# A change to a kernel

A Trainium2 kernel in raw Bass. Each change is traced through the code before it is run; then its result is given, and at the end why.

## The inputs

From the reference program:

~~~python
D_MODEL = 1024
BATCH = 1
SEQ = 256
DEPTH = 2
GRID_W = 64
CTX_LEN = 256
N_MIXERS = 4
EPS = 1e-6
ROPE_THETA = 10000.0
Q_BLOCK = 128
FNET_GROUPS = 8
FNET_GROUP_DIM = D_MODEL // FNET_GROUPS
DIFF_HEAD_DIM = 64
DIFF_HEADS = D_MODEL // (2 * DIFF_HEAD_DIM)
HGRN_EXPAND = 128
HGRN_HEADS = D_MODEL // HGRN_EXPAND
HGRN_HEAD_V = D_MODEL // HGRN_HEADS
HGRN_FORGET_DIM = HGRN_HEADS * HGRN_EXPAND
HGRN_CHUNK = 64
GQA_HEAD_DIM = 128
GQA_Q_HEADS = D_MODEL // GQA_HEAD_DIM
GQA_KV_HEADS = 2
GQA_GROUP = GQA_Q_HEADS // GQA_KV_HEADS
D_FF = -(-8 * D_MODEL // (3 * 256)) * 256
N_FNET_LAYERS = len(range(0, DEPTH, N_MIXERS))
N_DIFF_LAYERS = len(range(1, DEPTH, N_MIXERS))
N_HGRN_LAYERS = len(range(2, DEPTH, N_MIXERS))
N_GQA_LAYERS = len(range(3, DEPTH, N_MIXERS))
DEPTH_2 = 1
D_MIX = D_MODEL
D_LRU = D_MIX // 2
LRU_HEADS = 8
LRU_HEAD_DIM = D_LRU // LRU_HEADS
CONV_WIDTH = 4
LRU_C = 8.0
D_GLA = D_MIX - D_LRU
GLA_HEADS = 4
GLA_DV = D_GLA // GLA_HEADS
TOP_K = 2
def setup_inputs(seed=0):
    out = dict(first_inputs(seed))
    for name, value in second_inputs(seed + 1).items():
        if name != "x":
            out[name + "_2"] = value
    return out
def setup_inputs(seed=0):
    import zlib
    import numpy as np
    out = dict(_drawn_inputs(seed))
    spreads = {}
    factors = {'diff_q_gain': 3.458,
     'diff_k_gain': 4.78,
     'lru_br_2': 18.485,
     'lru_bi_2': 3.961,
     'gla_ba_2': 8.0,
     'b_coarse_2': 8.0,
     'b_fine_2': 8.0,
     'diff_subln_gain': 2.671}
    for name, (base, spread) in spreads.items():
        noise = np.random.default_rng([zlib.crc32(name.encode()), seed]).standard_normal(out[name].shape)
        drawn = base * np.exp(spread * noise) if base else spread * noise
        out[name] = __import__('jax').numpy.asarray(drawn.astype(out[name].dtype))
    for name, factor in factors.items():
        out[name] = (out[name] * factor).astype(out[name].dtype)
    return out
~~~

## The kernel

This version passes the check below. Parts that the changes do not touch are left out, as marked.

~~~python
import math
from contextlib import ExitStack
import numpy as np
import concourse.bass as bass
from concourse import mybir
F32 = mybir.dt.float32
F32R = mybir.dt.float32r
I32 = mybir.dt.int32
U32 = mybir.dt.uint32
ALU = mybir.AluOpType
ACT = mybir.ActivationFunctionType
AX = mybir.AxisListType.X
P = 128
D = 1024
KC = 8
# ... lines 16 to 19 left out
NE = 32
NP = NE // 2
EPS = 1e-6
LAM_INIT = 0.8 - 0.6 * math.exp(-0.3 * 1)
BW = 2048
# ... lines 25 to 73 left out
STREAM = [("ada", 0, 0, k) for k in range(6)]
FRONT = {0: [(0, 6), (0, 7)] + [(1, k) for k in range(5)], 1: [(1, k) for k in range(5, 8)], 2: [(2, k) for k in range(5)], 3: [(2, k) for k in range(5, 8)]}
_first = BLK["fin", 0, 0]
for _m, _t in enumerate(SPLIT):
    STREAM.append(_t)
    if 1 <= _m - _first <= 24:
        STREAM.append(("ada", 1) + divmod(_m - _first - 1, 8))
    if _t[0] == "fnet":
        STREAM += [("ada", 0, s, k) for s, k in FRONT.get(_t[1], ())]
    for _after, _s, _ks in ((("din", DIN[1]), 0, range(3)), (("din", DIN[2]), 0, (3,)), (("din", DIN[3]), 0, (4,)), (("din", DIN[4]), 0, (5,)),
# ... lines 84 to 86 left out
        if _t == _after:
            STREAM += [("ada", 2, _s, k) for k in _ks]
NPRE = len(STREAM)
MOE = []
for _p in range(NP + 1):
    if _p < NP:
# ... lines 93 to 95 left out
STREAM += MOE
PLACE = {t: n for n, t in enumerate(STREAM)}
NBLK = len(STREAM)
# ... lines 99 to 105 left out
class Signal:
    def __init__(self, sem, events):
        self.sem, self.value, self.count, self.total = sem, {}, 0, len(events)
# ... lines 109 to 111 left out
    def at(self, *name):
        return self.sem, self.value[name]
    def up(self, *name):
        self.count += 1
        assert self.value[name] == self.count, name
        return self.sem, 1
    def end(self):
        return self.sem, self.total
class Chain:
    def __init__(self, sem):
        self.sem, self.count = sem, 0
    def up(self):
        self.count += 1
        return self.sem, 1
    def now(self):
        return self.sem, self.count
def program(nc, wblk, cols_d, cons_d, small_d, wa2_d, xin_d, xnat_d, dft_d, rope_d, out_d):
    ctx = ExitStack()
    with ctx:
        def sb(name, shape, dt=F32):
            return ctx.enter_context(nc.sbuf_tensor(name, shape, dt))
        def sem(name):
            return ctx.enter_context(nc.semaphore(name))
        def signal(name, events):
            return Signal(sem(name), events)
# ... lines 137 to 199 left out
        hM = sb("hTm", [P, KC, L])
# ... lines 201 to 237 left out
            o = s * 48 + chunk6 * 8 + c
            return mod[:, layer, o:o + 1]
        eps = lcol[:, 60:61]
        ident, ones = con("ident"), con("ones")
        LAT, CX = (0, L), (L, L2)
        NORM_N = (L2, L2, L2, L, L, L, L)
        NORM_SQ = (None, chunks(FHID[0]), part(att, 0, KC, L2), part(att, 2048, KC, L), narrow(FHID[1]), sq5, xg[:, 0, :, :])
        NORM_STREAMS = ((LAT, CX), (LAT, CX), (LAT, CX), (LAT,), (LAT,), (LAT,), (LAT,))
        NORM_MOD = ((0, 0), (0, 3), (1, 0), (1, 3), (2, 0), (2, 3), None)
        NORM_GAIN = (("ng", 0), ("ng", 8), ("ng", 16), ("ng", 24), ("gmix", 0), ("gffn", 0), ("gfin", 0))
        NORM_A = {}
        for r in range(6):
            for s in range(len(NORM_STREAMS[r])):
                o = 8 * len(NORM_A)
                NORM_A[r, s] = amod[:, o:o + 8]
        NORM_A[6, 0] = col("gfin", 0, 8)
        NORM_DST = (None, FH[0], AH, FH[1], XH, hM, hM)
        SUM_BANK = (None, 5, 3, 5, 3, 5, 4)
        s_ring = [sem(f"ring{i}_landed") for i in range(RING2)]
        s_cols, s_cons, s_x = sem("cols_landed"), sem("cons_landed"), sem("x_landed")
        s_dft, s_small, s_wa2, s_out = sem("dft_landed"), sem("small_landed"), sem("wa2_landed"), sem("out_stored")
        s_rope_in = sem("rope_landed")
        s_tile = [sem(f"tile{t}_landed") for t in range(4)]
        FILL = [14, 7, 8, 9, 10, 11, 12, 13] + [(NPRE + i) % RING for i in range(RING)] + [4, 5, 6]
        slots, landings, uses = {}, {}, {}
        for n in range(NBLK):
            i = n - NPRE
# ... lines 265 to 273 stand in the diff
                return small[:, NSM - 1024:NSM + 1024]
            return ring[:, slot, :] if slot < RING else ring2[:, slot - RING, :] if slot < 13 else flat(tmp)
        s_hi = signal("weights_high", [(m, h) for m in range(len(SPLIT)) for h in range(4)])
        s_lov = signal("weights_low_dve", [(m, h) for m in range(len(SPLIT)) for h in dve_quarters(m)])
        s_log = signal("weights_low_pool", [(m, h) for m in range(len(SPLIT)) for h in pool_quarters(m)])
        def quarter(m, h):
            n = width(SPLIT[m]) // 4
            r = slice(h * n, (h + 1) * n)
            return block_of(SPLIT[m])[:, r], whi[:, m % 2, r], wlo[:, m % 2, r]
        events = []
        for m, t in enumerate(SPLIT):
            if t[0] in ("fnet", "fin"):
                mine = [[t + (0,)], [t + (1,)]]
            elif t[0] == "fout":
                kn = 4 if t[3] < 5 else 2
                mine = [[t[:3] + (4 * t[3] + kk,)] for kk in range(kn)]
                if t[3] == 5:
                    mine[-1:] = [[("fend",) + t[1:3] + (q,)] for q in range(4)]
            elif t[0] == "din" and t[1] < 4:
                mine = [[t + (0,)]]
            elif t[0] == "din":
                mine = [[t + (0,)], [t + (1,)]]
            else:
                mine = [[t]]
            mine[-1].append(("done", m))
            events += mine
        s_wmm = signal("weight_products", events)
        s_cond = signal("conditions_ready", [("c0",), ("c2",)])
        s_zero = signal("cleared", [("cact",), ("eps",), ("pick",), ("lx",), ("sT",)])
        events = []
        for n, (layer, s) in enumerate(SETS):
            mine = [[("sum", n)]] if layer == 1 else [[(n, k)] for k in range(8)]
            mine[-1].append(("rows", n))
            events += mine
        s_adam = signal("ada_products", events)
        s_adv = signal("ada_weighted", [(n, k) for n in (3, 4, 5) for k in range(8)])
        s_arow = signal("ada_rows", [(n,) for n in range(9)])
        s_adat = signal("ada_columns", [(n,) for n in range(9)])
# ... lines 312 to 319 stand in the diff
        s_ny = signal("normed", triples)
        s_nh = signal("normed_high", [t for t in triples if t[0] < 6])
        s_nl = signal("normed_low", [t for t in triples if 1 <= t[0] < 5])
        s_xsum = signal("token_squares", [(t,) for t in range(4)])
        s_xroot = signal("token_roots", [(0,)])
        s_fs = signal("token_waves_scaled", [(t,) for t in range(4)])
        s_a0 = signal("fnet_scales", [(0,)])
        s_d1 = signal("dft_tokens", [(c,) for c in range(KC)])
        s_za = signal("spectrum_scaled_act", [(c,) for c in range(0, KC, 2)])
        s_zv = signal("spectrum_scaled_dve", [(c,) for c in range(1, KC, 2)])
        s_dc = signal("spectrum_shifted", [(c,) for c in range(KC)])
        s_d2 = signal("dft_channels", [(c,) for c in range(KC)])
        s_d2q = signal("dft_sines_kept", [(c,) for c in range(KC)])
        s_d2s = signal("dft_joined", [(c,) for c in range(KC)])
        s_d2h = signal("dft_high", [(c,) for c in range(KC)])
        s_d2l = signal("dft_low", [(c,) for c in range(KC)])
# ... lines 336 to 379 left out
        s_xv = signal("mixer_dve", [("wll",), ("lam",), ("glr",), ("rate",), ("z",), ("gs",), ("cv", 0), ("cv", 1), ("gq",), ("gk",), ("gb",), ("cv", 2), ("cv", 3),
                                    ("gv", 0), ("qd",), ("kd",), ("gv", 1), ("la",), ("st", 0), ("st", 1), ("st", 2), ("u0",), ("u",)]
                      + [("sc", t2, h) for t2 in range(2) for h in range(4)] + [("scan", c) for c in range(4)] + [("ll", c) for c in range(4)]
                      + [("gdiag",), ("gm", 0), ("ml", 0), ("gm", 1), ("ml", 1)])
        s_xg = signal("mixer_pool", [("ke",), ("gx",)] + [("y", c) for c in range(4)] + [("osq", 0), ("osq", 1)])
        s_mxx = signal("mixer_added", [(c,) for c in range(KC)])
        TURN = ((0, 0), (1, 0), (0, 1), (1, 1))
        s_a5 = signal("router_gains", [("gain",), ("rows",), ("const",), ("rstd",)])
        s_cr = signal("router_constant", [("cr",)])
        s_z = signal("tokens_scaled", [(c,) for c in range(KC)])
        s_lg = signal("router_logits", [("lg",)])
        s_htr = signal("tokens_turned", TURN)
        s_hth = signal("tokens_high", TURN)
        s_htl = signal("tokens_low", TURN)
        s_gexp = signal("group_exp", [(t2,) for t2 in range(2)])
        s_texp = signal("top_exp", [(t2,) for t2 in range(2)])
# ... lines 396 to 402 stand in the diff
        r_spp = signal("r_spread", [(p,) for p in range(NP)])
        r_sc = signal("r_scattered", [(p, half) for p in range(NP) for half in range(2)])
        r_sel = signal("r_selected", [(q,) for q in range(8)])
        r_gxv = signal("r_gathered_dve", [(q, j) for q in range(8) for j in (0, 2)])
        r_gxa = signal("r_gathered_act", [(q, j) for q in range(8) for j in (1, 3)])
        r_sil = signal("r_gates", [(p,) for p in range(NP)])
        r_hid = signal("r_hidden", [(p,) for p in range(NP)])
        r_hidT = signal("r_hidden_turned", [(p,) for p in range(NP)])
        r_gw = signal("r_weights", [(p,) for p in range(NP)])
        r_sw = signal("r_weights_turned", [(p,) for p in range(NP)])
        r_gs = signal("r_slot_weights", [(p,) for p in range(NP)])
        r_oh = signal("r_out_high", [(p, half) for p in range(NP) for half in range(2)])
        r_ol = signal("r_out_low", [(p, half) for p in range(NP) for half in range(2)])
        d_dg = signal("d_diagonals", [("dg",)])
        d_bc = signal("d_factors", [("bc",)])
        d_hy = signal("d_normed", [(c,) for c in range(KC)])
# ... lines 419 to 526 left out
        def expert_block(tag):
            return block_of(tag).rearrange("p (k c) -> p k c", k=4)
# ... lines 529 to 534 left out
        def sync(e):
# ... lines 536 to 541 left out
            def room(i):
# ... lines 543 to 545 left out
                elif FILL[i] < RING:
                    used(STREAM[NPRE - RING + i - 8])
                elif i == 1:
                    e.wait_ge(*s_xp.end())
                    e.wait_ge(*s_xa.end())
                    e.wait_ge(*s_xv.end())
                    e.wait_ge(*s_xg.end())
                elif FILL[i] == 4:
                    e.wait_ge(*s_mxx.end())
                    e.wait_ge(*s_htr.end())
            for t in range(4):
                e.dma_start(xnat[:, t, :], xnat_d[:, t, :]).then_inc(s_tile[t], 16)
            for n, tag in enumerate(STREAM):
                i = n - NPRE
                if i >= RING2:
                    e.wait_ge(*s_rel.at(*STREAM[n - RING2]))
                elif i >= 0:
                    room(i)
# ... lines 564 to 586 stand in the diff
                t = e.matmul(bank[SUM_BANK[r]][:, 0:n], ones, NORM_SQ[r][:, c, 0:n], start=c == 0, stop=c == KC - 1)
            if cs[-1] == KC - 1:
                t.then_inc(*s_sum.up(r))
        def pe(e):
            def warm(n, b):
                constants_only(e, n, b)
            def ada_rows(n, ks):
                layer, s = SETS[n]
                for k in ks:
                    tag = ("ada", layer, s, k)
                    w = block_of(tag)
                    e.wait_ge(*landed(tag))
                    if k == 0 and n:
                        e.wait_ge(*s_arow.at(n - 1))
                        if n == 1:
                            e.wait_ge(*s_mod.at(0, 1))
                    for g in range(4):
# ... lines 604 to 622 left out
            def router(cs):
                for c in cs:
                    e.wait_ge(*s_sqv.at(5, c))
# ... lines 626 to 713 left out
            def ffn(layer, around, after_chunk, after_block):
                n = FN[layer]
                H, hsp = FH[layer], FHSP[layer]
                last = len(NORM_STREAMS[2 * layer + 1]) - 1
# ... lines 718 to 722 left out
                for what, k in FIRST_PAIRS:
                    if first[what] is None:
                        first[what] = parts(("fin", layer, what), KC)
                    if what == 0:
                        e.wait_ge(*s_nl.at(2 * layer + 1, k, last))
# ... lines 728 to 751 left out
                for half in range(2):
                    for kb in range(6):
                        kn = 4 if kb < 5 else 2
                        ws = parts(("fout", layer, half, kb), kn)
                        for kk in range(kn):
                            k = 4 * kb + kk
                            e.wait_ge(*s_hpl.at(layer, half, k))
                            hp = [hsp[:, k % NSP[layer], x, 0:n] for x in range(2)]
                            for q in (2, 3, 0, 1) if k == 0 and half == 0 else range(4):
# ... lines 761 to 769 left out
                                t = mm3(bank[(4 * half + q) % 6][:, 0:n], [w[:, kk, q * P:(q + 1) * P] for w in ws], hp, k == 0, k == FC - 1)
# ... lines 771 to 823 left out
            def scores(j):
# ... lines 825 to 828 left out
                elif j >= 2:
                    e.wait_ge(*s_sexp.at(j - 2))
                for c in range(2):
                    pr = slice(64 * c, 64 * c + 64)
# ... lines 833 to 953 left out
            def project(n, ms=range(2)):
# ... lines 955 to 957 left out
                if n >= 3:
# ... lines 959 to 961 left out
                    elif before in (6, 7):
# ... lines 963 to 993 left out
            def states():
# ... lines 995 to 997 left out
                for n in range(3):
                    half = slice(64 * (n % 2), 64 * (n % 2) + 64)
# ... lines 1000 to 1004 left out
            def chunk_scores():
# ... lines 1006 to 1008 left out
                for t2 in range(2):
                    for h in range(4):
                        m, hh = h // 2, h % 2
                        pr = slice(64 * hh, 64 * hh + 64)
# ... lines 1013 to 1017 left out
            def heads(m):
                for hh in range(2):
                    h = 2 * m + hh
                    pr = slice(64 * hh, 64 * hh + 64)
# ... lines 1022 to 1043 left out
            def mixer_out(b, ks):
# ... lines 1045 to 1047 left out
                elif ks[0] == 0:
# ... lines 1049 to 1131 left out
            with e.Else():
                s_sum.count -= 1
                pe_dense(e)
                pe_sums(e, 6)
        def gather(e, q, j):
            e.wait_ge(*r_sel.at(q))
            if q == 0:
                e.wait_ge(*(s_htl.at(1, 0) if j < 2 else s_htl.end()))
            elif j % 2:
                e.wait_ge(*r_hidT.at(2 * (q - 1) + j // 2))
            else:
                e.wait_ge(*r_sw.at(2 * (q - 1) + j // 2))
            for i in range(2):
                c = 4 * (j // 2) + 2 * i + j % 2
                for n in range(4):
                    t = e.matmul(gather_bank(q, j)[:, i * 256:(i + 1) * 256], h2[n % 2][:, n // 2, c * P:(c + 1) * P], Gs[:, q % 2, n // 2, :],
                                 start=n == 0, stop=n == 3)
            t.then_inc(*r_gxp.up(q, j))
        def pe_routed(e):
# ... lines 1151 to 1159 stand in the diff
                            t.then_inc(*s_rel.up(*tags[i]))
            def gate_up(p):
                q, o = p // 2, 128 * (p % 2)
                lhs = lambda k, i: xg[:, q % 2, k, o + 64 * i:o + 64 * i + 64]
                if 1 <= p < 15:
                    e.wait_ge(*r_gxa.at((p + 1) // 2, 1 if p % 2 else 3))
                else:
                    e.wait_ge(*(r_hidT.at(14) if p else r_gxa.at(0, 1)))
                if p == 0:
                    e.wait_ge(*r_gxv.at(0, 0))
                side_by_side(bank[4], p, "eg", 0, 0, lhs, True, False)
                if p % 2 == 0:
                    e.wait_ge(*r_gxv.at(q, 2))
                if p == 0:
                    e.wait_ge(*r_gxa.at(0, 3))
                side_by_side(bank[4], p, "eg", 1, 4, lhs, False, True)
                if 1 <= p < 15:
                    e.wait_ge(*r_gxv.at((p + 1) // 2, 0 if p % 2 else 2))
                elif p:
# ... lines 1179 to 1186 left out
            def spread(p):
                e.wait_ge(*r_gw.at(p))
                for t2 in range(2):
                    t = e.transpose(bank[5][:, t2 * P:(t2 + 1) * P], Gw[:, p % 2, t2, :], ident)
                t.then_inc(*r_spp.up(p))
            def down(p):
                lhs = lambda k, i: hidT[:, p % 2, k, 64 * i:64 * i + 64]
                e.wait_ge(*r_hidT.at(p))
                for half in range(2):
                    if p:
                        e.wait_ge(*r_ol.at(p - 1, half))
                    side_by_side(bank[6 + half], p, "ed", half, 0, lhs, True, True)
            def scatter(p, half):
                e.wait_ge(*r_sw.at(p))
                for part_ in range(2):
                    e.wait_ge(*(r_ol if part_ else r_oh).at(p, half))
                    for c in range(4 * half, 4 * half + 4):
# ... lines 1204 to 1211 stand in the diff
                    gate_up(p)
                if p >= 2:
                    for half in range(2):
                        scatter(p - 2, half)
                if p < NP:
                    turn_h(p)
                    spread(p)
                if 1 <= p <= NP:
                    down(p - 1)
# ... lines 1221 to 1230 stand in the diff
            e.matmul(bank[7][:, 0:L], ones, rst[:, 0, 0:L], start=True, stop=True).then_inc(*d_bc.up("bc"))
            e.wait_ge(*d_hm.end())
            for t2 in range(2):
                e.transpose(bank[4][0:NE, t2 * P:(t2 + 1) * P], comb[:, t2, :], ident).then_inc(*d_ct.up(t2))
            def all_tokens(p, name):
                for kh in range(2):
                    for i in range(2):
                        tag = (name, 2 * p + i, kh)
                        w = expert_block(tag)
                        e.wait_ge(*landed(tag))
                        for kk in range(4):
                            for f in range(4):
                                if kh == 0 and kk == 0:
                                    x = 2 * p + i
                                    if name == "eg":
                                        e.wait_ge(*d_wbc.at(2 * p + 1))
                                        if p:
# ... lines 1248 to 1250 left out
                                t = e.matmul(bank[4 + 2 * i + f // 2][:, (f % 2) * L:(f % 2 + 1) * L], w[:, kk, f * P:(f + 1) * P],
                                             hM[:, 4 * kh + kk, 0:L], start=kh == 0 and kk == 0 and f % 2 == 0, stop=kh == 1 and kk == 3,
                                             skip_group_check=True)
                        t.then_inc(*s_rel.up(*tag))
            def up(p):
                for i in range(2):
                    x = 2 * p + i
                    e.wait_ge(*d_selv.at(x))
                    e.wait_ge(*d_cta.at("comb"))
                    if p:
                        e.wait_ge(*d_hid.at(2 * p - 2, 3))
                    e.matmul(bank[4 + i][:, 0:L], selb[0:NE, :], combT[0:NE, :], start=True, stop=True).then_inc(*d_selp.up(x))
                all_tokens(p, "eg")
                all_tokens(p, "eu")
            def down(p):
                for half in range(2):
                    for i in range(2):
                        x = 2 * p + i
                        tag = ("ed", x, half)
                        w = expert_block(tag)
                        e.wait_ge(*landed(tag))
                        for q in range(4):
                            for k in range(4):
                                if q == 0 and half == 0:
                                    e.wait_ge(*d_hw.at(x, k))
                                t = e.matmul(acc(4 * half + q), w[:, k, q * P:(q + 1) * P], hide[:, p % 2, i, k, :],
                                             start=p == 0 and i == 0 and q % 2 == 0 and k == 0, stop=p == NP - 1 and i == 1 and k == 3,
                                             skip_group_check=True)
                        t.then_inc(*s_rel.up(*tag))
            for p in range(NP + 1):
                if p < NP:
# ... lines 1282 to 1288 stand in the diff
                while at[0] < min(upto, 4 * len(SPLIT)):
                    m, h = divmod(at[0], 4)
                    at[0] += 1
                    w, hi, _ = quarter(m, h)
                    if h == 0:
                        e.wait_ge(*landed(SPLIT[m]))
                        if m >= 2:
                            e.wait_ge(*s_wmm.at("done", m - 2))
                    e.activation(hi, w, ACT.Copy).then_inc(*s_hi.up(m, h))
            def arow_of(i):
                e.wait_ge(*s_adam.at("rows", i))
                if i:
                    e.wait_ge(*s_adat.at(i - 1))
                e.activation(arow[:, :], bank[7][:, :], ACT.Copy).then_inc(*s_arow.up(i))
            def square(r, c, ready):
                n = NORM_N[r]
                ready(c)
                e.activation(NORM_SQ[r][:, c, 0:n], xT[:, c, 0:n], ACT.Square).then_inc(*s_sqa.up(r, c))
            def squares(r, ready, cs):
                for c in cs:
                    square(r, c, ready)
# ... lines 1310 to 1313 left out
            def high(r):
                layer, chunk6 = NORM_MOD[r]
                dst = NORM_DST[r] if r == 5 else NORM_DST[r][0]
                for c in range(KC):
                    for s, (a, b) in enumerate(NORM_STREAMS[r]):
                        if c == 0:
                            e.wait_ge(*modulated(layer, s, chunk6))
                        e.wait_ge(*s_ny.at(r, c, s))
# ... lines 1322 to 1333 left out
            e.wait_ge(*s_xsum.end())
# ... lines 1335 to 1360 left out
            for c in range(KC):
# ... lines 1362 to 1371 left out
                if c >= 4:
                    for a in {4: (0,), 5: (2,), 6: (), 7: (4, 6)}[c]:
                        square(1, a, lambda a: e.wait_ge(*s_fnx.at(a, 1)))
            def ffn(layer, ready, after_norm, after_fin, after_block):
# ... lines 1376 to 1378 left out
                def high_pair(half, k):
# ... lines 1380 to 1383 left out
                    elif half and before < FC - 1:
                        e.wait_ge(*s_wmm.at("fout", layer, 0, before))
                    elif half:
                        e.wait_ge(*s_wmm.at("fend", layer, 0, 3))
                    e.activation(hsp[:, k % nsp, 0, 0:n], hid[:, k, 0:n], ACT.Copy).then_inc(*s_hph.up(layer, half, k))
                if layer:
                    squares(3, ready, (6,))
# ... lines 1391 to 1407 left out
                for half in range(2):
                    pairs_done = 0 if half else nsp
                    for kb in range(6):
                        kn = 4 if kb < 5 else 2
                        m = BLK["fout", layer, half, kb]
                        for kk in range(kn):
                            while pairs_done < min(FC, 4 * kb + kk + nsp):
                                high_pair(half, pairs_done)
                                pairs_done += 1
                            split(4 * (m + 1) + (kk + 1) * (4 // kn))
                        after_block(6 * half + kb)
            def early2(j):
# ... lines 1420 to 1422 left out
                if j in (8, 9):
                    a = 2 * (j - 8)
                    e.wait_ge(*s_hpl.at(0, 1, a))
                    square(2, a, lambda c: e.wait_ge(*s_fx.at(0, c, 1)))
# ... lines 1427 to 1430 left out
            squares(2, lambda c: e.wait_ge(*s_fx.at(0, c, 1)), (4, 6))
# ... lines 1432 to 1507 left out
            for b in range(4):
                split(4 * (BLK["dout", b] + 2))
                if b:
                    square(3, 2 * b - 2, lambda c: e.wait_ge(*s_ax.at(c)))
            def early4(j):
                if j in (8, 9):
# ... lines 1514 to 1516 left out
                    square(4, a, lambda c: e.wait_ge(*s_fx.at(1, c, 0)))
            ffn(1, lambda c: e.wait_ge(*s_ax.at(c)), lambda: None, lambda p: arow_of(7) if p == 8 else None, early4)
            def project(n):
# ... lines 1520 to 1522 left out
                if b in (0, 1, 2, 3, 8, 9):
# ... lines 1524 to 1527 left out
                    elif b < 4:
# ... lines 1529 to 1533 left out
            squares(4, lambda c: e.wait_ge(*s_fx.at(1, c, 0)), (4, 6))
# ... lines 1535 to 1600 left out
            e.activation(rstd, bank[5][:, 128:144].rearrange("p (t x) -> p x t", x=8)[:, 0, :], ACT.Sqrt, bias=eps, scale=1.0 / D).then_inc(*s_root.up(5))
            e.wait_ge(*s_a5.at("rstd"))
            for t2, q in TURN:
                e.wait_ge(*s_htr.at(t2, q))
                src, r = bank[TURN_BANK[t2, q]][:, :], slice(q * 512, (q + 1) * 512)
                e.activation(h2[0][:, t2, r], src, ACT.Copy, scale=rstd[:, t2:t2 + 1]).then_inc(*s_hth.up(t2, q))
            for t2 in range(2):
                o = 128 * t2
                e.wait_ge(*s_rv.at("m1", t2))
                e.activation(tiny[:, o + 48:o + 52], tiny[:, o:o + 4], ACT.Exp, bias=tiny[:, o + 38:o + 39],
                             accum_out=tiny[:, o + 52:o + 53]).then_inc(*s_gexp.up(t2))
            for t2 in range(2):
                o = 128 * t2
                e.wait_ge(*s_rv.at("d", t2))
                e.activation(tiny[:, o + 93:o + 94], tiny[:, o + 92:o + 93], ACT.Exp).then_inc(*s_texp.up(t2))
            act_gathered(e, 0, 1)
            act_gathered(e, 0, 3)
# ... lines 1618 to 1630 stand in the diff
        def act_gathered(e, q, j):
            e.wait_ge(*r_gxp.at(q, j))
            for i, dst, src, shift in gathered_chunks(q, j):
                t = e.activation(dst, src, ACT.Identity, bias=shift)
            t.then_inc(*r_gxa.up(q, j))
        def act_routed(e):
            for p in range(NP + 1):
                q = p // 2
                if p < NP:
                    e.wait_ge(*s_rel.at("eg", 2 * p + 1, 1))
                    if p:
                        e.wait_ge(*r_hid.at(p - 1))
                    e.activation(sgb, bank[4][:, :], ACT.Silu).then_inc(*r_sil.up(p))
                    e.wait_ge(*r_trp.at(p))
                    if p >= 2:
                        e.wait_ge(*s_rel.at("ed", 2 * p - 3, 1))
                    e.activation(hidT[:, p % 2, :, :], bank[4][:, :].rearrange("p (k n) -> p k n", k=4), ACT.Copy).then_inc(*r_hidT.up(p))
                if 1 <= p <= NP:
                    e.wait_ge(*r_gs.at(p - 1))
                    for half in range(2):
                        e.wait_ge(*s_rel.at("ed", 2 * p - 1, half))
                        if p >= 2:
                            e.wait_ge(*r_sc.at(p - 2, half))
# ... lines 1654 to 1657 left out
        def act_dense(e):
            for c in range(KC):
                e.wait_ge(*d_hy.at(c))
                e.activation(hM[:, c, :], hM[:, c, :], ACT.Identity, bias=modcol(2, 0, 3, c)).then_inc(*d_hm.up(c))
            e.wait_ge(*d_ct.at(1))
            e.activation(combT[0:NE, :], bank[4][0:NE, 0:L], ACT.Copy).then_inc(*d_cta.up("comb"))
            for p in range(NP):
# ... lines 1665 to 1670 left out
                for i in range(2):
                    x = 2 * p + i
                    e.wait_ge(*s_rel.at("eg", 2 * p + 1, 1))
# ... lines 1674 to 1677 left out
        def pool(e):
# ... lines 1679 to 1686 left out
            def split(upto):
                while at[0] < min(upto, len(SPLIT)):
                    m = at[0]
                    at[0] += 1
                    for h in pool_quarters(m):
                        w, hi, lo = quarter(m, h)
# ... lines 1693 to 1736 left out
            e.wait_ge(*s_ny.at(4, KC - 1, 0))
# ... lines 1738 to 1761 left out
        own_v = Chain(sem("dve_own"))
# ... lines 1763 to 1779 left out
        def dve(e):
            at = [0]
            def split(upto):
                while at[0] < min(upto, 4 * len(SPLIT)):
                    m, h = divmod(at[0], 4)
                    at[0] += 1
                    if h in dve_quarters(m):
                        w, hi, lo = quarter(m, h)
# ... lines 1788 to 1797 left out
            def weigh(p, s):
                n, k = 3 + p // 8, p % 8
                tag = ("ada", 1, p // 8, k)
                w, c = block_of(tag), cact[:, 0, k, s:s + 1]
                if s == 0:
                    e.wait_ge(*landed(tag))
                    if k:
                        e.wait_ge(*s_adv.at(n, k - 1))
                    elif n > 3:
# ... lines 1807 to 1813 left out
            def square(r, c, ready):
                n = NORM_N[r]
                ready(c)
                e.tensor_tensor(NORM_SQ[r][:, c, 0:n], xT[:, c, 0:n], xT[:, c, 0:n], ALU.mult).then_inc(*s_sqv.up(r, c))
            def squares(r, ready, cs):
                for c in cs:
                    square(r, c, ready)
# ... lines 1821 to 1831 left out
            def normed(r):
# ... lines 1833 to 1844 left out
                for c in range(KC):
                    for s, (a, b) in enumerate(NORM_STREAMS[r]):
                        y = (hM if r == 6 else NORM_SQ[r])[:, c, a:b]
                        e.scalar_tensor_tensor(y, xT[:, c, a:b], NORM_A[r, s][:, c:c + 1], rst[:, 0, a:b], ALU.mult, ALU.mult).then_inc(*s_ny.up(r, c, s))
# ... lines 1849 to 1902 left out
            for c in range(KC):
# ... lines 1904 to 1906 left out
                for s in range(2):
                    r = slice(s * L, (s + 1) * L)
                    e.scalar_tensor_tensor(xT[:, c, r], tmp[:, c % 4, r], modcol(0, s, 2, c), xT[:, c, r], ALU.mult, ALU.add).then_inc(*s_fnx.up(c, s))
                if c % 2:
                    square(1, c, lambda c: e.wait_ge(*s_fnx.at(c, 1)))
            mods(2)
            def ffn(layer, ready, after_fin, after_k):
# ... lines 1914 to 1936 left out
                for half in range(2):
                    pairs_done = 2 if half else nsp
                    for kb in range(6):
                        kn = 4 if kb < 5 else 2
                        m = BLK["fout", layer, half, kb]
                        for kk in range(kn):
                            while pairs_done < min(FC, 4 * kb + kk + nsp):
                                low_pair(half, pairs_done)
                                pairs_done += 1
                            split(4 * (m + 1) + (kk + 1) * (4 // kn))
                            after_k(6 * half + kb, kk)
                        if kb == 5:
                            for q in range(4):
# ... lines 1950 to 1953 left out
                                for s in range(ns):
                                    r = slice(s * L, (s + 1) * L)
# ... lines 1956 to 1961 left out
            def ada_fout(j, kk):
                if j < 2 and kk % 2:
                    weigh(22 + j, kk // 2)
                if (j, kk) == (5, 0):
                    mods(5)
                if j in (8, 9) and kk == 3:
                    square(2, 2 * j - 15, lambda c: e.wait_ge(*s_fx.at(0, c, 1)))
# ... lines 1969 to 1971 left out
            squares(2, lambda c: e.wait_ge(*s_fx.at(0, c, 1)), (5, 7))
# ... lines 1973 to 2034 left out
            def sum_values(i):
                r = slice(8 * i, 8 * i + 8)
# ... lines 2037 to 2040 left out
            def scale_values(i):
                r = slice(8 * i, 8 * i + 8)
# ... lines 2043 to 2081 left out
            for b in range(4):
# ... lines 2083 to 2086 left out
                square(3, 2 * b + 1, lambda c: e.wait_ge(*s_ax.at(c)))
            def early4(j, kk):
                if j in (8, 9) and kk == 3:
                    square(4, 2 * j - 15, lambda c: e.wait_ge(*s_fx.at(1, c, 0)))
            ffn(1, None, lambda p, m: mods(7) if (p, m) == (10, 1) else None, early4)
            def project(n):
# ... lines 2093 to 2095 left out
                if b in (4, 5, 6, 7):
# ... lines 2097 to 2100 left out
                    elif b == 5:
# ... lines 2102 to 2116 left out
            squares(4, lambda c: e.wait_ge(*s_fx.at(1, c, 0)), (5, 7))
# ... lines 2118 to 2152 left out
            for m in range(8):
                o = slice(m * 64, (m + 1) * 64)
# ... lines 2155 to 2172 left out
            for n in range(3):
# ... lines 2174 to 2176 left out
                for m in range(2):
                    for hh in range(2):
                        pr = slice(64 * hh, 64 * hh + 64)
# ... lines 2180 to 2223 left out
            def low_heads(pr):
                o2 = slice(4 + 2 * pr, 6 + 2 * pr)
# ... lines 2226 to 2242 left out
            for b in range(4):
# ... lines 2244 to 2249 left out
                for m in range(2):
                    square(5, 2 * b + m, lambda c: e.wait_ge(*s_mxx.at(c)))
# ... lines 2252 to 2258 left out
            def tokens_low(q):
                for t2 in range(2):
                    r = slice(q * 512, (q + 1) * 512)
# ... lines 2262 to 2297 left out
            e.wait_ge(*s_htr.end())
# ... lines 2299 to 2308 left out
            tokens_low(1)
            e.tensor_scalar(lcol[:, 62:63], lcol[:, 61:62], float(SLOTS), None, ALU.is_gt).then_inc(*own_v.up())
            e.wait_ge(*own_v.now())
            e.tensor_copy(flag[:, :], lcol[:, 62:63]).then_inc(*s_rv.up("flag"))
            dve_gathered(e, 0, 0)
            dve_gathered(e, 0, 2)
            e.wait_ge(*s_texp.at(1))
            e.wait_ge(*s_gexp.at(1))
            own(e.tensor_scalar(cols_of(94), cols_of(93), 1.0, None, ALU.add))
            own(e.tensor_tensor(cols_of(94), cols_of(94), cols_of(52), ALU.mult))
            for t in range(2):
                own(e.reciprocal(col_of(t, 95), col_of(t, 94)))
            own(e.tensor_tensor(cols_of(96), cols_of(95), cols_of(93), ALU.mult))
            own(e.tensor_tensor(cols_of(100, 8), cols_of(74, 8), wide(95, 8), ALU.mult))
            own(e.tensor_tensor(cols_of(116, 8), cols_of(84, 8), wide(96, 8), ALU.mult))
            own(e.tensor_tensor(cols_of(100, 8), cols_of(100, 8), cols_of(116, 8), ALU.add))
# ... lines 2325 to 2347 stand in the diff
            for t2 in range(2):
                for i in range(4):
                    t = e.tensor_scalar(Gs[:, q % 2, t2, 64 * i:64 * i + 64], slot_row, rkm[:, t2, 4 * q + i:4 * q + i + 1], None, ALU.is_equal)
            t.then_inc(*r_sel.up(q))
        def dve_gathered(e, q, j):
            e.wait_ge(*r_gxp.at(q, j))
            for i, dst, src, shift in gathered_chunks(q, j):
                t = e.tensor_scalar(dst, src, shift, None, ALU.add)
            t.then_inc(*r_gxv.up(q, j))
        def dve_routed(e):
            def slot_weights(p):
                if p >= 2:
                    e.wait_ge(*r_spp.at(p - 2))
                for t2 in range(2):
                    for i in range(2):
                        x = 2 * p + i
# ... lines 2364 to 2367 left out
            for p in range(NP + 1):
                q = p // 2
                if p < NP:
# ... lines 2371 to 2373 left out
                    e.wait_ge(*s_rel.at("eu", 2 * p + 1, 1))
# ... lines 2375 to 2378 left out
                    if p >= 2:
                        e.wait_ge(*r_sc.at(p - 2, 1))
# ... lines 2381 to 2383 left out
                if p >= 1:
                    e.wait_ge(*r_gs.at(p - 1))
                    for half in range(2):
                        r = slice(half * 512, (half + 1) * 512)
                        e.wait_ge(*r_oh.at(p - 1, half))
                        if p >= 2:
                            e.wait_ge(*r_sc.at(p - 2, half))
# ... lines 2391 to 2394 left out
                if p + 1 < NP:
                    slot_weights(p + 1)
        def dve_dense(e):
# ... lines 2398 to 2401 left out
            for c in range(KC):
                e.scalar_tensor_tensor(hM[:, c, :], xT[:, c, 0:L], A5[:, c:c + 1], bank[7][:, 0:L], ALU.mult, ALU.mult).then_inc(*d_hy.up(c))
            def select(x):
                e.tensor_copy(selb[0:NE, :], ident[0:NE, x:x + 1].to_broadcast([NE, P])).then_inc(*d_selv.up(x))
            for p in range(NP):
# ... lines 2407 to 2411 left out
                for i in range(2):
                    x = 2 * p + i
                    e.wait_ge(*s_rel.at("eu", 2 * p + 1, 1))
                    if p >= 2:
                        e.wait_ge(*s_rel.at("ed", 2 * p - 3, 1))
# ... lines 2417 to 2467 left out
def kernel(**inputs):
# ... lines 2469 to 2472 left out
    shapes = {"wblk": (NBLK, P, BW), "cols": (P, NCOL), "cons": (P, NCON), "small": (P, NSM), "wa2": (16, 256),
# ... lines 2474 to 2476 left out
    program(nc, ap["wblk"], ap["cols"], ap["cons"], ap["small"], ap["wa2"], ap["xin"], ap["xnat"], ap["dft"], ap["rope"], out)
# ... lines 2478 to 2482 left out
    wblk = np.zeros((NBLK, P, BW), np.float32)
    for n, t in enumerate(STREAM):
        if t[0] == "ada":
            m = w["w_ada_2"][0] if t[1] == 2 else w["w_ada"][t[1]]
            wblk[n] = m[t[3] * P:(t[3] + 1) * P, t[2] * BW:(t[2] + 1) * BW]
        elif t[0] == "fin":
            b = t[2] // 2 + (t[2] % 2) * (DFF // 256)
            wblk[n] = colblock(w["ffn_w_in"][t[1]], b)
        elif t[0] == "fout":
            kn = 4 if t[3] < 5 else 2
            wblk[n, :, :kn * 512] = rowblock(w["ffn_w_out"][t[1]], t[3], kn, t[2])
        elif t[0] == "eg":
            wblk[n] = rowblock(w["w_gate_2"][0, t[1]], t[2], 4, 0)
        elif t[0] == "eu":
            wblk[n] = rowblock(w["w_up_2"][0, t[1]], t[2], 4, 0)
        elif t[0] == "ed":
            wblk[n] = rowblock(w["w_down_2"][0, t[1]], 0, 4, t[2])
        else:
            name = {"fnet": "fnet_w_out", "din": "diff_w_in", "dout": "diff_w_out", "win": "w_in_2", "wout": "w_out_2"}[t[0]]
            wblk[n] = colblock(w[name][0], t[1])
# ... lines 2503 to 2540 left out
    for name, src in (("wr", "lru_wr_2"), ("wi", "lru_wi_2")):
        a = np.zeros((P, 4, P), np.float32)
        for h in range(8):
            r = slice(64 * (h % 2), 64 * (h % 2) + 64)
# ... lines 2545 to 2550 left out
    arrays = {"in_wblk": wblk, "in_cols": cols, "in_cons": cons, "in_dft": dft, "in_rope": rope, "in_small": small,
# ... lines 2552 to 2555 left out
~~~

## The check

Each version is built for the chip and then run in the instruction-level simulator with its race detector on. The run must end, and the outputs must be finite and agree with the reference within bounds. A version can fail by a data race, a semaphore race, a deadlock, NaN or inf, wrong values, a read of memory that it has not written, or a refusal by the build. The simulator fills memory that was never written with NaN and refuses most reads of bytes that still belong to an earlier tile.

## Change 1, to the kernel above

~~~diff
--- before.py
+++ after.py
@@ -265,9 +265,9 @@
             slot = n % RING if i < 0 else FILL[i % RING2]
             uses[slot] = uses.get(slot, 0) + 1
             slots[n], landings[n] = slot, uses[slot]
-        def landed(tag):
+        def landed(tag, quarter=3):
             n = PLACE[tag]
-            return s_ring[slots[n]], 16 * landings[n]
+            return s_ring[slots[n]], 16 * (landings[n] + (quarter if n >= NBLK - 2 else 0))
         def block_of(tag):
             slot = slots[PLACE[tag]]
             if slot == 14:
@@ -312,8 +312,8 @@
         s_mod = signal("modulation", [(n, s) for n in range(9) for s in range(1 if n >= 6 else 2)])
         def modulated(layer, s, chunk6):
             return s_mod.at(3 * layer + chunk6 // 2, s)
-        s_sqa = signal("squares_act", [(r, c) for r in range(1, 5) for c in range(0, KC, 2)] + [(6, c) for c in range(KC)])
-        s_sqv = signal("squares_dve", [(r, c) for r in range(1, 5) for c in range(1, KC, 2)] + [(5, c) for c in range(KC)])
+        s_sqa = signal("squares_act", [(r, c) for r in range(1, 5) for c in range(0, KC, 2)] + [(6, c) for c in range(KC - 1)])
+        s_sqv = signal("squares_dve", [(r, c) for r in range(1, 5) for c in range(1, KC, 2)] + [(5, c) for c in range(KC)] + [(6, KC - 1)])
         s_sum = signal("sums", [(r,) for r in range(1, 7)])
         s_root = signal("roots", [(r,) for r in range(1, 7)])
         triples = [(r, c, s) for r in (1, 2, 3, 4, 6) for c in range(KC) for s in range(len(NORM_STREAMS[r]))]
@@ -396,7 +396,7 @@
         s_rv = signal("routing_dve", [[(name, 0), (name, 1)] for name in ("m1", "asg", "d")] + [("rkm",), ("flag",), [("comb", 0), ("comb", 1)]])
         s_rank = signal("ranks", [("rank",)])
         s_rel = signal("experts_used", MOE)
-        s_done = signal("experts_done", [(0,), (1,)])
+        s_done = signal("experts_done", [("all",)])
         s_fin = signal("final_added", [(c,) for c in range(KC)])
         r_gxp = signal("r_gathered", [(q, j) for q in range(8) for j in (1, 0, 3, 2)])
         r_trp = signal("r_turned", [(p,) for p in range(NP)])
@@ -564,23 +564,29 @@
                 elif n >= RING:
                     used(STREAM[n - RING])
                 w = width(tag)
-                e.dma_start(block_of(tag)[:, 0:w], wblk[n, :, 0:w]).then_inc(landed(tag)[0], 16)
+                if n < NBLK - 2:
+                    e.dma_start(block_of(tag)[:, 0:w], wblk[n, :, 0:w]).then_inc(landed(tag)[0], 16)
+                elif n == NBLK - 1:
+                    for kk in range(4):
+                        r = slice(512 * kk, 512 * kk + 512)
+                        for m in (n - 1, n):
+                            e.dma_start(block_of(STREAM[m])[:, r], wblk[m, :, r]).then_inc(landed(tag)[0] if m == n else landed(STREAM[m])[0], 16)
                 if n == 17:
                     e.dma_start(xT[:, :, :], xin_d).then_inc(s_x, 16)
                 if n == 30:
                     e.dma_start(small[:, 0:NSM], small_d).then_inc(s_small, 16)
                     e.dma_start(wa2[:, :], wa2_d).then_inc(s_wa2, 16)
-            for c in (0, 4):
-                e.wait_ge(*s_ny.at(6, c + 3, 0))
-                e.dma_start(out_d[:, c:c + 4, :], hM[:, c:c + 4, :]).then_inc(s_out, 16)
-            e.wait_ge(s_out, 32)
+            for c, n in ((0, 4), (4, 2), (6, 2)):
+                e.wait_ge(*s_ny.at(6, c + n - 1, 0))
+                e.dma_start(out_d[:, c:c + n, :], hM[:, c:c + n, :]).then_inc(s_out, 16)
+            e.wait_ge(s_out, 48)
         def constants_only(e, n, b):
             for _ in range(n):
                 e.matmul(bank[b][:, :], ones, cons[:, 0:512], start=True, stop=True)
         def pe_sums(e, r, cs=range(KC)):
             n = NORM_N[r]
             for c in cs:
-                if c % 2 and r < 6:
+                if (c % 2 if r < 6 else c == KC - 1):
                     e.wait_ge(*s_sqv.at(r, c))
                 else:
                     e.wait_ge(*s_sqa.at(r, c))
@@ -1151,9 +1157,10 @@
             def side_by_side(out, p, name, half, kcs, lhs, start, stop):
                 tags = [(name, 2 * p + i, half) for i in range(2)]
                 ws = [expert_block(tag) for tag in tags]
-                e.wait_ge(*landed(tags[0]))
-                e.wait_ge(*landed(tags[1]))
                 for kk in range(4):
+                    if kk == 0 or PLACE[tags[1]] == NBLK - 1:
+                        e.wait_ge(*landed(tags[0], kk))
+                        e.wait_ge(*landed(tags[1], kk))
                     for i in range(2):
                         t = e.matmul(out[64 * i:64 * i + 64, :], lhs(kcs + kk, i), ws[i][:, kk, :], start=start and kk == 0, stop=stop and kk == 3)
                         if kk == 3:
@@ -1204,8 +1211,6 @@
                         t = e.matmul(acc(c), osp[:, part_, c * P:(c + 1) * P], Sw[:, p % 2, :], start=p == 0 and part_ == 0 and c % 2 == 0,
                                      stop=p == NP - 1 and part_ == 1, skip_group_check=True)
                 t.then_inc(*r_sc.up(p, half))
-                if p == NP - 1:
-                    e.wait_ge(*r_sc.at(p, half)).then_inc(*s_done.up(half))
             for p in range(NP + 2):
                 q = p // 2
                 if p < NP:
@@ -1221,10 +1226,9 @@
                 if q < 7:
                     gather(e, q + 1, 2 * (p % 2) + 1)
                     gather(e, q + 1, 2 * (p % 2))
-            constants_only(e, 3, 5)
             pe_sums(e, 6)
         def pe_dense(e):
-            s_rel.count = s_done.count = 0
+            s_rel.count = 0
             e.wait_ge(*r_gxa.at(0, 3))
             e.wait_ge(*r_gxv.at(0, 2))
             e.wait_ge(*d_dg.at("dg"))
@@ -1282,7 +1286,7 @@
                     up(p)
                 if p >= 1:
                     down(p - 1)
-            e.wait_ge(*s_rel.end()).then_inc(s_done.sem, 2)
+            e.wait_ge(*s_rel.end()).then_inc(*s_done.up("all"))
         def act(e):
             at = [0]
             def split(upto):
@@ -1618,13 +1622,13 @@
             e.wait_ge(*s_rv.at("flag"))
             over = e.value_load(flag[0:1, 0:1], min_val=0, max_val=1)
             def last_norm():
-                squares(6, lambda c: e.wait_ge(*s_fin.at(c)), range(KC))
+                squares(6, lambda c: e.wait_ge(*s_fin.at(c)), range(KC - 1))
                 root(6)
             with e.If(over == 0):
                 act_routed(e)
                 last_norm()
             with e.Else():
-                s_sqa.count -= KC
+                s_sqa.count -= KC - 1
                 s_root.count -= 1
                 act_dense(e)
                 last_norm()
@@ -2325,23 +2329,25 @@
             e.tensor_tensor(grouped(comb), in_group(100), by_group(44), ALU.mult).then_inc(*s_rv.up("comb", 0))
             e.wait_ge(*s_rv.at("comb", 1))
             over = e.value_load(flag[0:1, 0:1], min_val=0, max_val=1)
-            def last_norm():
+            def last_norm(ready):
                 for c in range(KC):
                     if c % 4 == 0:
-                        e.wait_ge(*s_done.at(c // 4))
+                        ready(c // 4)
                     added_last(c)
+                square(6, KC - 1, lambda c: e.wait_ge(*s_fin.at(c)))
                 normed(6)
             def added_last(c):
                 e.scalar_tensor_tensor(xT[:, c, 0:L], acc(c), modcol(2, 0, 5, c), xT[:, c, 0:L], ALU.mult, ALU.add).then_inc(*s_fin.up(c))
             with e.If(over == 0):
                 dve_routed(e)
-                last_norm()
+                last_norm(lambda half: e.wait_ge(*r_sc.at(NP - 1, half)))
             with e.Else():
                 s_fin.count -= KC
                 s_ny.count -= KC
+                s_sqv.count -= 1
                 own_v.count -= 1
                 dve_dense(e)
-                last_norm()
+                last_norm(lambda half: e.wait_ge(*s_done.at("all")))
         def dve_select(e, q):
             if q >= 2:
                 e.wait_ge(*r_gxp.at(q - 2, 2))
~~~

### Trace

**Step 1. The diff, hunk by hunk.**
- `landed(tag, quarter=3)`: for `n >= NBLK - 2` the threshold becomes 16*(landings + quarter) on `s_ring[slot]`.
- `s_sqa` loses (6, 7); `s_sqv` gains it as its last event.
- `s_done` shrinks to one event, "all".
- Sync loop: block NBLK-2 is not loaded at its own turn. At NBLK-1 both blocks are loaded as four 512-column DMAs each, every one adding 16 to its slot's semaphore. The output goes out as three DMAs, and the wait is `s_out` at 48.
- `pe_sums`: for r = 6, chunk 7 waits on `s_sqv`.
- `side_by_side`: waits move inside the kk loop; for the last pair they are per quarter.
- `scatter`: the relay to `s_done` goes. `pe_routed` loses three warm matmuls into bank 5. `pe_dense` resets only `s_rel`, and its end raises "all".
- ACT: `last_norm` squares seven chunks; its Else rewinds by 7.
- DVE: `last_norm(ready)` waits on `r_sc` or `s_done`, squares chunk 7 and rewinds `s_sqv` by 1 in Else.

**Step 2. Threshold arithmetic on the ring semaphores.**
Let a last block be landing L of its slot. Earlier landings leave the semaphore at 16(L-1). Four quarter DMAs raise it to 16(L+3). `landed(tag)` with quarter 3 gives 16(L+3), so the dense branch, which calls `landed(tag)`, waits for everything. The routed branch asks for 16L, 16(L+1), 16(L+2) and 16(L+3) at kk = 0..3. The end value agrees, so no wait hangs. The two blocks are fewer than RING2 apart, hence in different slots with different semaphores.

**Step 3. Are the two slots free when written?**
At n = NBLK-2 the loop still runs `e.wait_ge(*s_rel.at(*STREAM[n - RING2]))` although it issues nothing. At NBLK-1 it waits for the other slot. Both waits precede all eight DMAs in the sync program, so no overwrite of a block in use follows.

**Step 4. Does each intermediate threshold name one particular quarter?**
The writer is

`for kk in range(4): ... for m in (n - 1, n): e.dma_start(...[:, r], ...).then_inc(..., 16)`

There is no wait between kk trips. For one slot, quarters 0, 1, 2 and 3 are thus in flight together, all on the same `s_ring[slot]`. The reader, for the pair whose second tag is NBLK-1, does `e.wait_ge(*landed(tags[0], kk))` and then `e.matmul(..., ws[i][:, kk, :], ...)`.

At kk = 0 the threshold is 16 above the base. The DMA page of the Trainium skill states that a DMA's 16 is made of separate +1s from SDMA engines that finish independently, and that completion is not FIFO per issuing engine. With 128 partitions, k = 16. Engine 0 may have posted for quarters 0 and 1 while engine 15 has posted for none. Example: engines 0 to 7 finish both quarters, 8 + 8 = 16, and the kk = 0 wait passes while the partitions carried by engines 8 to 15 lack quarter 0. The same page names exactly this case, two DMAs in flight sharing one semaphore, and reports stale partitions from it.

So the waits at kk = 0, 1 and 2 can be met by different sets of increments. Only kk = 3 is the full sum. Issue from one queue does not repair this.

**Step 5. Is there a side wait that fixes the order?**
Before this loop, `down(15)` waits on `r_hidT.at(15)` and, for half 1, on `r_ol.at(14, 1)`. Both come from compute engines and say nothing of the quarters. Sync issues the eight DMAs after two `s_rel` waits and waits for no landing between them. Elsewhere the code keeps separately consumed transfers apart: `s_tile = [sem(f"tile{t}_landed") for t in range(4)]`. Here nothing closes the question: the fault is a wait that different increments can meet, and behind it an unordered read of weights.

**Step 6. Does the order of MOE matter?**
The lines building MOE are left out. If the last two tags are ("ed",30,1) and ("ed",31,1), both waits per kk are partial. The test `PLACE[tags[1]] == NBLK - 1` is evidently aimed at this pair. If the tail were another pair, the quarter DMAs would still share one semaphore; whether a partial wait then exists rests on unseen lines.

**Step 7. `s_out`.**
Three DMAs share it, but the only wait is 48, the full sum. Output slices are chunks 0-3, 4-5 and 6-7, after `s_ny` at chunks 3, 5 and 7. Complete and disjoint.

**Step 8. Squares of norm 6.**
ACT ups (6,0)..(6,6), seven events; the Else rewinds 7. DVE ups (6,7) after (5,7), last in `s_sqv`; the Else rewinds 1. `pe_sums` picks DVE for c = 7 only. The write goes to `xg[:, 0, 7, :]`, all operands in SBUF. DVE reaches it after `r_sc.at(15, 1)`, so PE's matmuls on `xg` in routed mode, which complete in program order before it, are done. The read of xT chunk 7 follows `s_fin.at(7)`. ACT touches chunks 0..6, disjoint. In dense mode `s_rel.end()` covers the readers, whatever `hide` aliases.

**Step 9. Removed relay and warm matmuls.**
now waits on `r_sc.at(15, half)`, raised by the last scatter matmul itself. With half 0 it reads acc(0..3) while PE may scatter half 1 into acc(4..7). The definition of `acc` is left out; the start flag on even c suggests two chunks per bank, so banks differ, and the old relay allowed the same overlap. The three matmuls into bank 5 produced nothing read. `pe_sums` writes bank 4 after `s_sqa.at(6, 0)`, which follows ACT's own last reads of bank 4.

**Step 10. `s_done`.**
In the routed branch nobody waits on or raises it. In the dense branch PE raises it once, to 1, and both DVE calls wait for 1. Both calls agree.

**Step 11. Weighing.**
Counts, slots, branches and output slices hold together. The quarter landings do not: four DMAs in flight feed one ring semaphore while PE takes thresholds 16, 32 and 48 above the base as if they named quarters 0, 1 and 2. The data race on the weight columns is a consequence of that wait, so the semaphore race should be reported first. Values might well come out right under an in-order simulation, but the race detector is on. The forecast is a failure by semaphore race.

Verdict before the run: it fails with a semaphore race (chance of passing: 10 in 100).

### Result

The version failed with a semaphore race.

~~~text
SemaphoreRace: PE (I-15426) waits for semaphore $100 ring0_landed >= 912, which can be met by SP (I-881) (incremented it to 912) and also by SP (I-887) (incremented it to 960): on hardware the wait may pass after either.
~~~

## Trying a fix

Step 4 found it: PE's `ring0_landed >= 912` is the kk = 0 threshold, met by SP I-881 at 912 or I-887 at 960. Each quarter needs its own semaphore. The four in `s_tile`, used at 16 at the start, serve; both blocks' quarters make 48. Dense `down` waits on all four.

~~~diff
--- before.py
+++ after.py
@@ -268,5 +268,7 @@
         def landed(tag, quarter=3):
             n = PLACE[tag]
-            return s_ring[slots[n]], 16 * (landings[n] + (quarter if n >= NBLK - 2 else 0))
+            if n >= NBLK - 2:
+                return s_tile[quarter], 48
+            return s_ring[slots[n]], 16 * landings[n]
         def block_of(tag):
             slot = slots[PLACE[tag]]
@@ -571,5 +573,5 @@
                         r = slice(512 * kk, 512 * kk + 512)
                         for m in (n - 1, n):
-                            e.dma_start(block_of(STREAM[m])[:, r], wblk[m, :, r]).then_inc(landed(tag)[0] if m == n else landed(STREAM[m])[0], 16)
+                            e.dma_start(block_of(STREAM[m])[:, r], wblk[m, :, r]).then_inc(s_tile[kk], 16)
                 if n == 17:
                     e.dma_start(xT[:, :, :], xin_d).then_inc(s_x, 16)
@@ -1273,5 +1275,6 @@
                         tag = ("ed", x, half)
                         w = expert_block(tag)
-                        e.wait_ge(*landed(tag))
+                        for kk in range(4 if PLACE[tag] >= NBLK - 2 else 1):
+                            e.wait_ge(*landed(tag, kk))
                         for q in range(4):
                             for k in range(4):
~~~

Each quarter semaphore holds 16 from its token tile and gains 32 from the two blocks, so 48 counts every increment and no other quarter can meet it. The late increments likely follow the early ones through the chain that ends in `s_rel`. The risk is a left-out line that also raises or waits on `s_tile`, or a second fault that the first hid. No semaphore is added, so the hardware total is unchanged. Chance of passing: 84 in 100.

The patched version passed the check.

The pass confirms that whole sums per quarter satisfy the detector; the patched version was not run on a chip. The patch cures the fault and keeps the split. That `s_tile` has no other late use rested on left-out lines, which the pass supports. In dense `down`, block ("ed", 30, 1) now also waits for its partner's quarters. The printed 912 is the routed branch's kk = 0 threshold, where dense `down` asked for 960, so the failing run took the routed branch and not this one.

## Why change 1 failed

The rule: for a wait for at least a count that DMA increments make up, an increment that it did not count is safe only when ordered after the wait or after the increments that it counted. Later quarters had neither order. Before the change each landing of a slot was one DMA, and from `i >= RING2` on, the slot's next load waited for `s_rel`, raised by PE after the wait.

A chip would be exposed too: by the Trainium skill's DMA page, the engines post their +1 independently, so early increments of later quarters could let the matmul read old weights (not run here).

The trace in hindsight. Step 4 decided it, and step 2's arithmetic holds.

Step 6 left the order of MOE open. The printed code fixes it: `assert self.value[name] == self.count, name` in `Signal.up` checks the order in which `side_by_side` raises `s_rel`, and its last call raises ("ed", 30, 1) and then ("ed", 31, 1). Both blocks were therefore awaited quarter by quarter, and the message confirms a partial wait on one of them.

Step 9's view that the `acc` halves sit in separate banks rests on left-out lines. The removed relay, the three output DMAs and the moved square of chunk 7 stay in the patched version, which passed, though no run tested any of them alone.

To carry over. When one DMA is split into pieces consumed one by one, check for each wait that every increment it does not count is ordered after the wait or after the increments it counts. For pieces in flight together, a semaphore for each piece, or for each group awaited together, with a wait for its full sum gives this; issue order on one queue does not make partial sums name a piece.
